# A change to a kernel

A Trainium2 kernel in raw Bass. Each change is traced through the code before it is run; then its result is given, and at the end why.

## The inputs

From the reference program:

~~~python
D_MODEL = 1024
BATCH = 1
SEQ = 512
DEPTH = 1
CHUNK = 64
D_MIX = D_MODEL
D_SSM = D_MIX // 2
D_ATT = D_MIX - D_SSM
SSM_GROUP = 16
N_SSM_GROUPS = D_SSM // SSM_GROUP
SSM_STATE = 64
HEAD_DIM = 64
N_HEADS = D_ATT // HEAD_DIM
LEFT_CHUNKS = 8
BAND = (LEFT_CHUNKS + 1) * CHUNK
MAX_REL = 128
D_FF = -(-8 * D_MODEL // (3 * 256)) * 256
D_IN = D_SSM + 3 * D_ATT
EPS = 1e-6
DT_MIN = 1e-3
DT_MAX = 1e-1
DEPTH_2 = 4
N_MIXERS = 3
SB_HEAD_DIM = 128
SB_HEADS = D_MODEL // SB_HEAD_DIM
DIFF_HALF_DIM = 128
DIFF_HEADS = D_MODEL // (2 * DIFF_HALF_DIM)
MEM_HEAD_DIM = 64
MEM_HEADS = 4
MEM_LEN = 256
MEM_WIDTH = MEM_HEADS * MEM_HEAD_DIM
MIX_WIDTH = D_MODEL
IN_WIDTH = 3 * MIX_WIDTH + MEM_WIDTH
OUT_IN_WIDTH = MIX_WIDTH + MEM_WIDTH
CONV_WIDTH = 3
D_FF_2 = -(-8 * D_MODEL // (3 * 256)) * 256
BLOCK_Q = 128
N_DIFF = (DEPTH_2 + 1) // 3
N_CONV = DEPTH_2 // 3
NORM_EPS = 1e-6
HEAD_NORM_EPS = 1e-5
LAMBDA_STD = 0.1
_drawn_inputs = setup_inputs
def setup_inputs(seed=0):
    out = dict(first_inputs(seed))
    for name, value in second_inputs(seed + 1).items():
        if name != "x":
            out[name + "_2"] = value
    return out
def setup_inputs(seed=0):
    import zlib
    import numpy as np
    out = dict(_drawn_inputs(seed))
    spreads = {}
    factors = {'ssm_lam_re': 8.0,
     'ssm_b_glu': 6.737,
     'lam_k1_2': 8.0,
     'g_diff_head_2': 4.678,
     'g_mem_2': 8.0,
     'g_final_2': 2.741}
    for name, (base, spread) in spreads.items():
        noise = np.random.default_rng([zlib.crc32(name.encode()), seed]).standard_normal(out[name].shape)
        drawn = base * np.exp(spread * noise) if base else spread * noise
        out[name] = __import__('jax').numpy.asarray(drawn.astype(out[name].dtype))
    for name, factor in factors.items():
        out[name] = (out[name] * factor).astype(out[name].dtype)
    return out
~~~

## The kernel

This version passes the check below. Parts that the changes do not touch are left out, as marked.

~~~python
import math
from contextlib import ExitStack
import concourse.bass as bass
from concourse import mybir
F32 = mybir.dt.float32
F32R = mybir.dt.float32r
ALU = mybir.AluOpType
ACT = mybir.ActivationFunctionType
AX = mybir.AxisListType
P = 128
T = 512
TT = T // P
D = 1024
KD = D // P
FF = 2816
KF = FF // P
DS = 512
GRP, HG, NS = 32, 16, 64
# ... lines 19 to 21 left out
NL = 4
NH2, DH2 = 8, 128
MEM, MH, MD = 256, 4, 64
WIN2 = 3 * D + MH * MD
KO = (D + MH * MD) // P
BANK = 512
UNIT = 2048
NEG, BIG = -1e30, 3e38
EPS, HEPS = 1e-6, 1e-5
U_IN1, U_GLU, U_OUT1 = 0, 8, 9
U_GU1 = U_OUT1 + 4
# ... lines 33 to 39 stand in the diff
ZQ = {0: 0, 2: 128, 3: 512, 1: 1024}
ZW = 1280
def wk(j):
    return T - P * j
def wq(i):
# ... lines 45 to 47 left out
C_CONV = 126
# ... lines 49 to 60 left out
def loop(eng, n, body, peel=1):
    for i in range(peel):
        body(i)
    if n > peel:
        with eng.Fori(peel, n) as i:
            body(i)
def build(nc, A, out, ext_dram):
    with ExitStack() as ctx:
        sems = {}
        def S(name):
            if name not in sems:
                sems[name] = ctx.enter_context(nc.semaphore(name))
            return sems[name]
        top = [1152]
        def at(name, offset, shape, dt=F32):
            return nc.alloc_sbuf_tensor_at(name, shape, dt, offset=offset)
        def place(nbytes):
            o = top[0]
            top[0] += (nbytes + 31) // 32 * 32
            return o
        x = at("x", place(KD * T * 4), [P, KD, T])
        H0 = place(2 * KD * T * 4)
        hh = at("hh", H0, [P, KD, T], F32R)
        hl = at("hl", H0 + KD * T * 4, [P, KD, T], F32R)
        A0 = place(KF * 2 * T * 4)
        act2 = at("act2", A0, [P, KF, 2, T], F32R)
        raw = at("raw", place(2 * UNIT * 4), [P, 2, UNIT])
        whi = at("whi", place(2 * UNIT * 4), [P, 2, UNIT], F32R)
        wlo = at("wlo", place(2 * UNIT * 4), [P, 2, UNIT], F32R)
        KV0 = place(2 * NL * 2 * MEM * 4)
        km = at("km", KV0, [P, NL, 2, MEM])
        vm = at("vm", KV0 + NL * 2 * MEM * 4, [P, NL, 2, MEM])
        GS0 = place(2 * T * 4)
        gs = at("gs", GS0, [P, 2, T])
        mq = at("mq", GS0, [P, 2, T])
        US0 = place(2 * T * 4)
# ... lines 97 to 103 stand in the diff
        negones = at("negones", place(P * 4), [P, P], F32R)
        mask = at("mask", place(P * 4), [P, P])
        cap = at("cap", place(P * 4), [P, P])
        cols = at("cols", place(152 * 4), [P, 152])
        rstdc = at("rstdc", place(TT * 4), [P, TT])
        sd = at("sd", place(TT * 4), [P, TT])
        epsc = at("epsc", place(4), [P, 1])
        hepsc = at("hepsc", place(4), [P, 1])
        mx = at("mx", place(32), [P, 2, 4])
        ngm = at("ngm", place(2 * 16), [P, 2, 4])
        sums = at("sums", place(2 * 16), [P, 2, 4])
        rec = at("rec", place(2 * 16), [P, 2, 4])
# ... lines 116 to 132 left out
        q2 = at("q2", QKV2, [P, 8, T])
        k2 = at("k2", QKV2 + 16384, [P, 8, T])
        v2 = at("v2", QKV2 + 32768, [P, TT, D])
        vf = at("vf", QKV2 + 32768, [P, 8, T])
# ... lines 137 to 140 left out
        ps = ctx.enter_context(nc.psum_tensor("ps", [P, 8 * BANK], F32))
        def bank(b, w=BANK, off=0):
            return ps[:, b * BANK + off:b * BANK + off + w]
        def col(c, n=1):
            return cols[:, c:c + n]
# ... lines 146 to 151 left out
        w_in2 = [A["w_in_2"][l].rearrange("(k p) n -> p k n", p=P) for l in range(NL)]
# ... lines 153 to 157 left out
        hi_made, lo_made, unit_used = S("hi_made"), S("lo_made"), S("unit_used")
        acc_free = S("acc_free")
# ... lines 160 to 163 left out
        mix_hi, mix_ready = S("mix_hi"), S("mix_ready")
        const_step, const_ready = S("const_step"), S("const_ready")
        G_GU1, G_KV, G_L0 = 8, 30, 38
        def g_in(l):
            return G_L0 + 35 * l
        def g_gu(l):
# ... lines 170 to 175 stand in the diff
        rows_a = at("rows_a", KV0 + 8192, [P, P])
        rows_b = at("rows_b", KV0 + 8192 + 512, [P, P])
        rows_s = at("rows_s", KV0 + 8192 + 1024, [P, 3, P])
        craw = at("craw", KV0 + 8192 + 2560, [P, 2, 4, 2, NS])
        ext = at("ext", H0 + 32768 - 2560, [P, 640])
        ldt = at("ldt", KV0 + 8192 + 6656, [P, 2])
        bt = at("bt", GS0, [P, 4, 2, P])
        ct = at("ct", US0, [P, ST, 2, 32])
        pbuf = [at(f"pbuf{i}", H0 + 5120 * i, [P, ZW]) for i in range(2)]
# ... lines 185 to 193 left out
        gl = at("gl", H0 + 8192, [P, 4, T], F32R)
        sig = at("sig", H0 + 16384, [P, 4, T])
        ze = at("ze", H0, [P, ZW])
        zu = at("zu", H0 + 5120, [P, ZW])
        uh = [at(f"uh{i}", H0 + 10240 + 10240 * i, [P, ZW], F32R) for i in range(2)]
        ul = [at(f"ul{i}", H0 + 15360 + 10240 * i, [P, ZW], F32R) for i in range(2)]
        az = [at(f"az{i}", H0 + 10240 + 10240 * i, [P, ZW]) for i in range(2)]
        osq = [at(f"osq{i}", H0 + 20480 + 2048 * i, [P, T]) for i in range(2)]
        dbias = at("dbias", H0 + 24576, [P, T])
# ... lines 203 to 212 stand in the diff
        def bcl(ap2, n):
            m = ap2.shape[1]
            return ap2.rearrange("p (m a) -> p m a", a=1).broadcast_to([P, m, n])
        n_small = [0]
        LAMBDA_INIT = 0.8 - 0.6 * math.exp(-0.3)
        block = ctx.enter_context(nc.Block())
        @block.sync
        def _(sp):
            sp.dma_start(xtok[:, :, :], A["x"][0].rearrange("(t p) d -> p t d", p=P)).then_inc(S("x_loaded"), 16)
            def load(slot, kn, cn, src, need):
                dst = raw[:, slot, 0:kn * cn].rearrange("p (k n) -> p k n", n=cn)
                if need is not None:
                    sp.wait_ge(lo_made, need)
                sp.dma_start(dst, src).then_inc(loaded[slot], 16)
            def pair_loop(n, u0, kn, cn, src_of, peel=0, per=2):
                def turn(i):
                    where, need = [], []
                    for j in range(per):
                        w, k0, kk, c0, step = src_of(j)
                        where.append((w, k0, kk, c0 + step * i if isinstance(i, int) else sp.snap(i * step + c0)))
                        u = u0 + j
                        if isinstance(i, int):
                            v = u + per * i - 1
                            need.append(v if v > 0 else None)
                        else:
                            need.append(sp.snap(i * per + (u - 1)))
                    for j in range(per):
                        w, k0, kk, off = where[j]
                        load((u0 + j) % 2, kk, cn, w[:, k0:k0 + kk, bass.ds(off, cn)], need[j])
                loop(sp, n, turn, peel)
# ... lines 243 to 248 left out
            load(U_GLU % 2, 4, 512, w_glu[:, 0:4, :], U_GLU - 1)
            pair_loop(2, U_OUT1, KD, 256, lambda j: (w_out1, 0, KD, 256 * j, 512))
            def memory():
                sp.wait_ge(S("mix_ready"), 8)
                sp.dma_start(mtok[:, :, :], A["mem_2"][0].rearrange("(t p) d -> p t d", p=P)).then_inc(S("mem_loaded"), 16)
            swiglu(U_GU1, w_g1, 0, w_u1, 0, w_d1, memory)
            for l in range(NL):
                for j in range(2):
                    u = U_KV + 2 * l + j
# ... lines 258 to 265 stand in the diff
                sp.wait_ge(S("out_tile"), 2 * (t + 1))
                sp.dma_start(out[P * t:P * t + P, :], otok[:, t, :]).then_inc(S("stored"), 16)
            sp.wait_ge(S("stored"), 16 * TT)
        @block.gpsimd
        def _(pool):
            g = nc.gpsimd
            g.memset(ident[:, :], 0.0).then_inc(const_step, 1)
# ... lines 273 to 297 left out
            for t in range(ST + 1):
                if t < ST:
# ... lines 300 to 302 left out
                    g.tensor_tensor(sx[0][:, :], sm[0][:, :], sm[1][:, :], ALU.add).then_inc(S("ssm_x"), 1)
# ... lines 304 to 315 left out
        def _(act):
# ... lines 317 to 349 left out
            def ahead(u0, i=0, per=0, j=0):
                v = u0 + j + 2
                if isinstance(i, int):
                    v += per * i
                    if v < UNITS:
                        high(v % 2, 16 * (v // 2 + 1), v - 1)
                else:
                    high(v % 2, i * (8 * per) + 16 * (v // 2 + 1), i * per + (v - 1))
            def residual(r, tiles=range(KD)):
                for t in tiles:
                    n = KD * r + t
                    act.wait_ge(x_new, n + 1)
                    if has_h(r):
                        a.activation(hh[:, t, :], x[:, t, :], ACT.Identity,
                                     scale=col(gain_col(r) + t)).then_inc(h_hi, 1)
# ... lines 365 to 403 left out
            def hankel(h):
                src = bass.AP(tensor=ext_dram.tensor, offset=640 * h, ap=[[1, P], [1, T]])
# ... lines 406 to 417 left out
            for t in range(NH1 + 1):
                if t < NH1:
# ... lines 420 to 423 left out
                    for i in range(4):
                        z = pbuf[t % 2][:, ZQ[i]:ZQ[i] + wq(i)]
                        a.activation(z, z, ACT.Exp, bias=ngm[:, t % 2, i:i + 1],
                                     accum_out=sums[:, t % 2, i:i + 1]).then_inc(S("a1_exp"), 1)
# ... lines 428 to 438 left out
            for c in range(4):
                if c < 3:
                    act.wait_ge(S("glu_done"), c + 1)
                else:
                    act.wait_ge(unit_used, U_GLU + 1)
                a.activation(sig[:, c, :], bank(c), ACT.Sigmoid, bias=col(C_BGLU + c)).then_inc(S("sig"), 1)
            def half_norm(n, src):
                for c in range(4):
# ... lines 447 to 453 left out
                    a.activation(sqb[:, m % 2, :], src[:, c, :], ACT.Square).then_inc(S("hn_sq"), 1)
                act.wait_ge(S("hn_ssum"), n + 1)
                a.activation(rstd[:, :], bank(6), ACT.Sqrt, bias=epsc[:, :], scale=1.0 / DS).then_inc(S("hn_sd"), 1)
                for c in range(4):
                    m = 4 * n + c
                    act.wait_ge(S("hn_y"), m + 1)
                    slot = (4 if n == 0 else 0) + c
                    a.activation(act2[:, slot, 0, :], src[:, c, :], ACT.Copy).then_inc(mix_hi, 1)
# ... lines 462 to 466 left out
            def memory_norm():
                act.wait_ge(S("mem_loaded"), 16)
                for t in range(2):
                    a.activation(gs[:, :, :].rearrange("p a n -> p (a n)"), mtok[:, t, :], ACT.Square,
                                 accum_out=sums[:, 0, t:t + 1]).then_inc(S("mem_sq"), 1)
                    act.wait_ge(S("mem_sq"), t + 1)
                a.activation(rec[:, 0, 0:2], sums[:, 0, 0:2], ACT.Sqrt, bias=epsc[:, :], scale=1.0 / D).then_inc(S("mem_sd"), 1)
            swiglu(0, U_GU1, G_GU1, 1, memory_norm)
            for k in range(KD):
                act.wait_ge(S("mem_tr"), k + 1)
                a.activation(mh[:, k, :], bank(k, MEM), ACT.Identity, scale=col(C_MEM + k)).then_inc(S("mem_hi"), 1)
            norm(2)
# ... lines 479 to 499 stand in the diff
                    z = ps[:, 3 * BANK * (t % 2):3 * BANK * (t % 2) + ZW]
                    if t < NH2:
                        act.wait_ge(S("k_z"), n + 1)
                        if t:
# ... lines 504 to 506 left out
                        a.activation(ze[:, :], ze[:, :], ACT.Exp, scale=-1.0).then_inc(S("k_e"), 1)
                        act.wait_ge(S("k_e"), 3 * n + 2)
                        a.activation(ze[:, :], ze[:, :], ACT.Ln, bias=1.0).then_inc(S("k_e"), 1)
                    if 1 <= t <= NH2:
                        act.wait_ge(S("k_cap"), 2 * n)
                        a.activation(az[(t - 1) % 2][:, :], ps[:, 3 * BANK * ((t - 1) % 2):3 * BANK * ((t - 1) % 2) + ZW], ACT.Exp).then_inc(S("k_a"), 1)
                    if t < NH2:
# ... lines 514 to 516 left out
                        a.activation(uh[t % 2][:, :], zu[:, :], ACT.Copy).then_inc(S("k_uh"), 1)
                    if t >= 2:
                        act.wait_ge(S("k_o"), n - 1)
                        a.activation(act2[:, t - 2, 0, :], bank(6 + t % 2), ACT.Copy).then_inc(mix_hi, 1)
            def differential():
                act.wait_ge(S("d_lamsum"), 1)
                a.activation(lam[:, 2:4], bank(3, 2), ACT.Exp).then_inc(S("d_lamexp"), 1)
                for hd in range(4):
                    for c in range(2):
                        m = 2 * hd + c
                        act.wait_ge(S("d_ngm"), m + 1)
                        for i in range(4):
                            z = pbuf[c][:, ZQ[i]:ZQ[i] + wq(i)]
                            a.activation(z, z, ACT.Exp, bias=ngm[:, c, i:i + 1],
                                         accum_out=sums[:, c, i:i + 1]).then_inc(S("d_exp"), 1)
                    act.wait_ge(S("d_tr"), hd + 1)
                    a.activation(ptb[0][:, :], ps[:, 3 * BANK:3 * BANK + ZW], ACT.Copy).then_inc(S("d_pt"), 1)
                    act.wait_ge(S("d_pv"), hd + 1)
                    for d in range(2):
                        a.activation(osq[d][:, :], bank(6 + d), ACT.Square).then_inc(S("d_sq"), 1)
                    act.wait_ge(S("d_ssum"), hd + 1)
                    a.activation(ors[:, :], bank(3), ACT.Sqrt, bias=hepsc[:, :], scale=1.0 / 256).then_inc(S("d_sd"), 1)
# ... lines 539 to 566 stand in the diff
                    residual(4 + 2 * l, (2 * p, 2 * p + 1))
                swiglu(1 + l, u0 + L_GU, g_gu(l), 4 + 2 * l)
            norm(11)
            for t in range(TT):
                for d in range(2):
                    n = 2 * t + d
                    act.wait_ge(S("out_tr"), n + 1)
                    a.activation(otok[:, t, 512 * d:512 * d + 512], bank(n % 4), ACT.Copy).then_inc(S("out_tile"), 1)
        @block.vector
        def _(dve):
            v = nc.vector
            chain = [0]
            def link(ins):
                chain[0] += 1
                ins.then_inc(S("vec_chain"), 1)
                dve.wait_ge(S("vec_chain"), chain[0])
            def residual(r, wait, src, mode):
                def finish(t):
                    if has_h(r):
                        hn = KD * h_index(r) + t
                        dve.wait_ge(h_hi, hn + 1)
                        if r == 0 and t == 6:
                            dve.wait_ge(S("ext_stored"), 16)
                        v.scalar_tensor_tensor(out=hl[:, t, :], in0=x[:, t, :], scalar=col(gain_col(r) + t),
                                               in1=hh[:, t, :].bitcast(F32), op0=ALU.mult,
                                               op1=ALU.subtract).then_inc(h_ready, 1)
                def add_square(t):
                    n = KD * r + t
                    dve.wait_ge(sq_ready, n + 1)
                    if t == 0:
                        v.tensor_copy(sqacc[:, :], sqb[:, n % 2, :]).then_inc(sq_summed, 1)
                    else:
                        dve.wait_ge(sq_summed, n)
                        v.tensor_tensor(sqacc[:, :], sqacc[:, :], sqb[:, n % 2, :], ALU.add).then_inc(sq_summed, 1)
# ... lines 601 to 625 left out
            def swiglu(s, u0, gc, r):
                def turn(i):
# ... lines 628 to 643 left out
                    at_ = 2 * i if isinstance(i, int) else i * 2
# ... lines 645 to 703 left out
            for r in range(2):
                for c in range(4):
                    src = ps[:, (2 + r) * BANK + P * c:(2 + r) * BANK + P * c + P].rearrange("p (j g h) -> p j g h", j=4, g=2)
                    for gi in range(2):
                        rows = slice(NS * gi, NS * gi + NS)
# ... lines 709 to 738 left out
            def out_pair(g, dst, scale=1.0):
                src = ps[:, 2 * BANK * (g % 2):2 * BANK * (g % 2) + 2 * BANK].rearrange("p (a n) -> p a n", a=2)
                v.scalar_tensor_tensor(out=dst, in0=src, scalar=scale, in1=bc(rstd[:, :], 2),
                                       op0=ALU.mult, op1=ALU.mult).then_inc(acc_free, 1)
            def out_tokens(par, dst):
                src = ps[:, 2 * BANK * par:2 * BANK * par + 2 * BANK].rearrange("p (t n) -> p t n", t=TT)
                v.tensor_tensor(dst, src, bcl(rstdc[:, :], 256), ALU.mult).then_inc(acc_free, 1)
            def input_matrix():
# ... lines 747 to 764 left out
                for r in range(2):
                    link(v.tensor_tensor(t1, braw[:, r, :, :], bcl(pr(12), HG), ALU.mult))
                    link(v.tensor_tensor(t2, braw[:, 1 - r, :, :], bcl(pr(13), HG), ALU.mult))
                    for gi in range(2):
                        rows = slice(NS * gi, NS * gi + NS)
# ... lines 770 to 848 left out
            def half_norm(n, src, g, slot0):
                for c in range(4):
                    m = 4 * n + c
                    if n == 1:
                        dve.wait_ge(S("sig"), c + 1)
                        v.tensor_tensor(src[:, c, :], src[:, c, :], sig[:, c, :], ALU.mult).then_inc(S("y_gated"), 1)
                    dve.wait_ge(S("hn_sq"), m + 1)
                    if c == 0:
                        v.tensor_copy(sqacc[:, :], sqb[:, m % 2, :]).then_inc(S("hn_sum"), 1)
                    else:
                        dve.wait_ge(S("hn_sum"), m)
                        v.tensor_tensor(sqacc[:, :], sqacc[:, :], sqb[:, m % 2, :], ALU.add).then_inc(S("hn_sum"), 1)
# ... lines 861 to 865 left out
                for c in range(4):
                    m = 4 * n + c
                    dve.wait_ge(mix_hi, m + 1)
                    v.tensor_tensor(act2[:, slot0 + c, 1, :], src[:, c, :], act2[:, slot0 + c, 0, :].bitcast(F32),
                                    ALU.subtract).then_inc(mix_ready, 1)
            half_norm(0, ya, C_ATT, 4)
            half_norm(1, yu, C_SSM, 0)
            residual(1, lambda t: dve.wait_ge(unit_used, U_OUT1 + t // 2 + 1) if t % 2 else dve.wait_ge(resid_done, t // 2 + 1), lambda t: bank((4 + t) % 8), "add")
# ... lines 874 to 876 left out
            for t in range(2):
                v.tensor_scalar(mtok[:, t, :], mtok[:, t, :], rec[:, 1, t:t + 1], None, ALU.mult).then_inc(S("mem_scaled"), 1)
            residual(2, lambda t: down_tile(U_DN1, 4, t), lambda t: bank(t), "add")
# ... lines 880 to 886 left out
            def kv_turn(i):
                for j in range(2):
                    dve.wait_ge(unit_used, U_KV + 2 * i + j + 1 if isinstance(i, int) else i * 2 + (U_KV + j + 1))
                    src = ps[:, 2 * BANK * j:2 * BANK * j + 2 * BANK].rearrange("p (a n) -> p a n", a=2)[:, :, 0:MEM]
                    dst = (km, vm)[j][:, bass.ds(i, 1), :, :].rearrange("p o a n -> p (o a) n")
                    v.tensor_scalar(dst, src, 1.0, None, ALU.mult).then_inc(acc_free, 1)
            loop(dve, NL, kv_turn, peel=0)
# ... lines 894 to 916 stand in the diff
                    if 1 <= t <= NH2:
                        z = ps[:, 3 * BANK * ((t - 1) % 2):3 * BANK * ((t - 1) % 2) + 3 * BANK]
                        dve.wait_ge(S("k_cum"), n)
                        z3 = z.rearrange("p (b n) -> p b n", b=3)[:, :, 0:P]
                        v.tensor_tensor(z3, z3, bc(cap[:, :], 3), ALU.min).then_inc(S("k_cap"), 1)
                        v.tensor_tensor(z[:, ZK[3]:ZK[3] + P], z[:, ZK[3]:ZK[3] + P], cap[:, :], ALU.min).then_inc(S("k_cap"), 1)
                    if t < NH2:
                        z = ps[:, 3 * BANK * (t % 2):3 * BANK * (t % 2) + ZW]
# ... lines 925 to 927 left out
                        v.scalar_tensor_tensor(out=zu[:, :], in0=z, scalar=0.0, in1=ze[:, :], op0=ALU.max,
                                               op1=ALU.add).then_inc(S("k_u"), 1)
# ... lines 930 to 938 left out
            def differential(m0):
                for c in range(2):
                    v.tensor_tensor(lam[:, c:c + 1], col(C_LAM + 2 * c), col(C_LAM + 2 * c + 1), ALU.mult).then_inc(S("d_lam"), 1)
# ... lines 942 to 950 left out
                for hd in range(4):
# ... lines 952 to 954 left out
                    for c in range(2):
                        m = 2 * hd + c
                        dve.wait_ge(S("d_z"), m + 1)
                        for i in range(4):
                            v.tensor_tensor(pbuf[c][:, ZQ[i]:ZQ[i] + wq(i)], ps[:, ZQ[i]:ZQ[i] + wq(i)],
                                            dbias[:, T - wq(i):T], ALU.add).then_inc(S("d_s"), 1)
                        for i in range(4):
                            dve.wait_ge(S("d_s"), 4 * m + i + 1)
                            v.tensor_reduce(mx[:, c, i:i + 1], pbuf[c][:, ZQ[i]:ZQ[i] + wq(i)], AX.X, ALU.max).then_inc(S("d_mx"), 1)
                        dve.wait_ge(S("d_mx"), 4 * (m + 1))
                        v.tensor_scalar(ngm[:, c, :], mx[:, c, :], -1.0, None, ALU.mult).then_inc(S("d_ngm"), 1)
# ... lines 966 to 969 left out
                    for i in range(4):
                        z = pbuf[0][:, ZQ[i]:ZQ[i] + wq(i)]
                        v.tensor_scalar(z, z, rec[:, 0, i:i + 1], None, ALU.mult).then_inc(S("d_p"), 1)
                    for i in range(4):
                        z = slice(ZQ[i], ZQ[i] + wq(i))
                        dve.wait_ge(S("d_p"), 8 * hd + i + 1)
                        v.scalar_tensor_tensor(out=pbuf[0][:, z], in0=pbuf[1][:, z], scalar=rec[:, 1, i:i + 1],
                                               in1=pbuf[0][:, z], op0=ALU.mult, op1=ALU.add).then_inc(S("d_p"), 1)
                        if i == 3:
                            dve.wait_ge(S("d_p"), 8 * hd + 8)
                    dve.wait_ge(S("d_sd"), hd + 1)
                    link(v.reciprocal(ors[:, :], ors[:, :]))
                    for d in range(2):
                        v.scalar_tensor_tensor(out=us[:, d, :], in0=bank(6 + d), scalar=gdiff[:, d:d + 1], in1=ors[:, :],
# ... lines 984 to 1032 stand in the diff
                residual(r + 1, lambda t: down_tile(u0 + L_DN, 10 * (l + 1) + 4, t), lambda t: bank(t), "add")
            norm(11)
            dve.wait_ge(rstd_ready, 36)
            for t in range(KD):
                v.scalar_tensor_tensor(out=x[:, t, :], in0=x[:, t, :], scalar=col(C_FIN2 + t), in1=rstd[:, :],
                                       op0=ALU.mult, op1=ALU.mult).then_inc(S("out_scaled"), 1)
        @block.tensor
        def _(pe):
            mm, tr = nc.tensor.matmul, nc.tensor.transpose
# ... lines 1042 to 1045 left out
            def unit_ready(u, i=0, per=0):
                pe.wait_ge(lo_made, u + 1 + per * i if isinstance(i, int) else i * per + (u + 1))
            def feature_tiles(slot, banks, xh, xl, kn=KD, n=2, k0=0, first=True, last=True, gate=None, outer_k=True, ks=None):
                ends = {}
                ks = range(kn) if ks is None else ks
                order = [(k, c) for k in ks for c in range(n)] if outer_k else [(k, c) for c in range(n) for k in ks]
                for k, c in order:
                    if gate is not None and c == 0:
                        gate(k)
                    w = slice(k * P * n + P * c, k * P * n + P * c + P)
                    ends[c] = three(banks(c), whi[:, slot, w], wlo[:, slot, w], xh(k0 + k), xl(k0 + k),
                                    first and k == 0, last and k == kn - 1)
                return ends
            def token_tiles(slot, par, th, tl, n=TT, step=256):
                for t in range(n):
                    dst = ps[:, 2 * BANK * par + step * t:2 * BANK * par + step * t + 256]
                    for k in range(KD):
                        hs, ls = th[:, k, P * t:P * t + P], tl[:, k, P * t:P * t + P]
                        w = slice(256 * k, 256 * k + 256)
                        mm(dst, hs, whi[:, slot, w], start=k == 0, stop=False, skip_group_check=True)
                        mm(dst, ls, whi[:, slot, w], start=False, stop=False, skip_group_check=True)
                        e = mm(dst, hs, wlo[:, slot, w], start=False, stop=k == KD - 1, skip_group_check=True)
                return e
            XH, XL = (lambda k: hh[:, k, :]), (lambda k: hl[:, k, :])
            AH, AL = (lambda k: act2[:, k, 0, :]), (lambda k: act2[:, k, 1, :])
            def norm_sum(r, b=6):
                pe.wait_ge(sq_summed, KD * (r + 1))
# ... lines 1073 to 1128 left out
            for t in range(NH1 + 2):
                if t < NH1:
                    h, f, rows = t, t // 2, slice(64 * (t % 2), 64 * (t % 2) + 64)
# ... lines 1132 to 1151 left out
                if t >= 2:
                    h = t - 2
                    f, r0 = h // 2, 64 * (h % 2)
# ... lines 1155 to 1161 left out
            def y_out(i):
                pe.wait_ge(S("ssm_y"), 2 * i + 2)
                c, j = i // 4, i % 4
                dst = ps[32 * j:32 * j + 32, (4 + c) * BANK:(5 + c) * BANK]
# ... lines 1166 to 1168 left out
            for i in range(ST + 2):
                if i < ST:
                    c, rows = i // 4, slice(32 * (i % 4), 32 * (i % 4) + 32)
# ... lines 1172 to 1197 left out
            def swiglu(s, u0, gc, r):
                first_turn(r, u0, 4, 0)
                with pe.Fori(1, FF // 256) as i:
                    for j in range(2):
                        unit_ready(u0 + j, i, 2)
                        pe.wait_ge(acc_free, i * 2 + (gc + j - 1))
                        feature_tiles((u0 + j) % 2, lambda c: bank(4 + 2 * j + c), XH, XL)[1].then_inc(unit_used, 1)
                def down(i):
                    for j in range(6):
                        slot = (u0 + 22 + j) % 2
# ... lines 1208 to 1216 left out
                        ends[3].then_inc(unit_used, 1)
# ... lines 1218 to 1221 left out
            for k in range(KD):
                pe.wait_ge(x_new, 2 * KD + k + 1)
# ... lines 1224 to 1226 left out
            pe.wait_ge(S("mem_ready"), KD)
            norm_sum(2)
            norm_row(2)
            def kv(i):
                for j in range(2):
                    unit_ready(U_KV + j, i, 2)
                    if not (isinstance(i, int) and i == 0):
                        pe.wait_ge(acc_free, G_KV + 2 * i + j - 1 if isinstance(i, int) else i * 2 + (G_KV + j - 1))
                    slot = (U_KV + j) % 2
                    if j == 0:
                        e = feature_tiles(slot, lambda c: bank(c, MEM), lambda k: mh[:, k, :], lambda k: ml[:, k, :])[1]
                    else:
                        e = token_tiles(slot, 1, mh, ml, n=2, step=BANK)
# ... lines 1240 to 1279 stand in the diff
                    if t < NH2:
                        base = 3 * BANK * (t % 2)
                        if t >= 2:
                            pe.wait_ge(S("k_a"), n - 1)
                        elif t == 0:
                            pe.wait_ge(mix_ready, m0 + 2)
                        for j in (0, 1, 3, 2):
                            e = mm(ps[:, base + ZK[j]:base + ZK[j] + wk(j)], k2[:, t, P * j:P * j + P], q2[:, t, P * j:T],
# ... lines 1288 to 1299 left out
                    if t >= 2:
                        h = t - 2
                        pe.wait_ge(S("k_a"), n - 1)
                        if h >= 2:
                            pe.wait_ge(mix_ready, m0 + 2 + h - 1)
# ... lines 1305 to 1308 left out
            def differential(m0):
                pe.wait_ge(S("d_lam"), 2)
                pe.wait_ge(mix_ready, m0 + 2)
                mm(bank(3, 2), ones[:, :], lam[:, 0:2], start=True, stop=True).then_inc(S("d_lamsum"), 1)
                pe.wait_ge(S("d_lamexp"), 1)
                for hd in range(4):
# ... lines 1315 to 1331 left out
                    for d in range(2):
                        for j in range(4):
                            e = mm(bank(6 + d, T - P * j, P * j), v2[:, j, 256 * hd + P * d:256 * hd + P * d + P],
                                   ptb[0][:, ZK[j]:ZK[j] + wk(j)], start=j == 0, stop=j == 3, skip_group_check=True)
                    e.then_inc(S("d_pv"), 1)
                    pe.wait_ge(S("d_sq"), 2 * hd + 2)
                    mm(bank(3), ones[:, :], osq[0][:, :], start=True, stop=False)
                    mm(bank(3), ones[:, :], osq[1][:, :], start=False, stop=True).then_inc(S("d_ssum"), 1)
                    pe.wait_ge(S("d_sd"), hd + 1)
# ... lines 1341 to 1371 stand in the diff
                        if j:
                            ends[0].then_inc(resid_done, 1)
                        ends[1].then_inc(unit_used, 1)
                for half in range(2):
                    loop(pe, 2, lambda i: out_proj(half, i), peel=0)
                swiglu(1 + l, u0 + L_GU, g_gu(l), 4 + 2 * l)
            norm_sum(11)
            norm_row(11)
            pe.wait_ge(S("out_scaled"), KD)
# ... lines 1381 to 1395 left out
def kernel(**inputs):
# ... lines 1397 to 1407 left out
    ext_dram = nc.dram_tensor("bias_rows", (NH1, 640), _mybir.dt.float32, kind="Internal").ap()
# ... lines 1409 to 1411 left out
~~~

## The check

Each version is built for the chip and then run in the instruction-level simulator with its race detector on. The run must end, and the outputs must be finite and agree with the reference within bounds. A version can fail by a data race, a semaphore race, a deadlock, NaN or inf, wrong values, a read of memory that it has not written, or a refusal by the build. The simulator fills memory that was never written with NaN and refuses most reads of bytes that still belong to an earlier tile.

## Change 1, to the kernel above

~~~diff
--- before.py
+++ after.py
@@ -33,7 +33,7 @@
 U_DN1 = U_GU1 + 2 * (FF // 256)
 U_KV = U_DN1 + 12
 U_L0 = U_KV + 2 * NL
-L_QK, L_V, L_MQ, L_O, L_GU, L_DN = 0, 8, 12, 13, 21, 43
+L_V, L_O, L_GU, L_DN = 9, 13, 21, 43
 PER_LAYER = 55
 UNITS = U_L0 + NL * PER_LAYER
 ZK = {0: 0, 1: 512, 3: 896, 2: 1024}
@@ -97,7 +97,8 @@
         us = at("us", US0, [P, 2, T])
         rstd = at("rstd", place(T * 4), [P, T])
         sqacc = at("sqacc", place(T * 4), [P, T])
-        sqb = at("sqb", place(2 * T * 4), [P, 2, T])
+        SQB0 = place(2 * T * 4)
+        sqb = at("sqb", SQB0, [P, 2, T])
         ident = at("ident", place(P * 4), [P, P])
         ones = at("ones", place(P * 4), [P, P])
         negtri = at("negtri", place(P * 4), [P, P], F32R)
@@ -170,6 +171,9 @@
             return g_in(l) + 13
         def u_layer(l):
             return U_L0 + PER_LAYER * l
+        def mix_index(l, slot):
+            order = (0, 1, 8, 2, 3, 9, 4, 5, 6, 7) if l == 2 else (8, 9, 0, 1, 2, 3, 4, 5, 6, 7)
+            return 8 + 10 * l + order.index(slot)
         braw = at("braw", QKV1 + 16384, [P, 2, ST, HG])
         bpre = at("bpre", QKV1 + 16384 + 2048, [P, 2, ST, 32])
         prep = at("prep", place(20 * ST * 4), [P, 20, ST])
@@ -203,10 +207,10 @@
         dist = at("dist", H0 + 26624, [P, T])
         dneg = at("dneg", H0 + 28672, [P, T])
         ors = at("ors", H0 + 30720, [P, T])
-        mp = [at(f"mp{i}", H0 + 4096 * i, [P, 4, MEM]) for i in range(2)]
-        mt = [at(f"mt{i}", H0 + 8192 + 4096 * i, [P, 2, T]) for i in range(2)]
-        cv = at("cv", H0, [P, T + 2])
-        cy = [at(f"cy{i}", H0 + 4096 + 2048 * i, [P, T]) for i in range(2)]
+        mp = at("mp", A0 + 4 * 2 * T * 4, [P, 4, MEM])
+        mt = at("mt", A0 + 5 * 2 * T * 4, [P, 2, T])
+        cv = at("cv", SQB0, [P, T + 2])
+        cy = [at(f"cy{i}", US0 + 2048 * i, [P, T]) for i in range(2)]
         def bc(ap2, n):
             m = ap2.shape[1]
             return ap2.rearrange("p (a m) -> p a m", a=1).broadcast_to([P, n, m])
@@ -258,8 +262,11 @@
                     load(u % 2, KD, 256, w_kv2[l][:, :, 256 * j:256 * j + 256], u - 1)
             for l in range(NL):
                 u0 = u_layer(l)
-                pair_loop(6, u0, KD, 256, lambda j: (w_in2[l], 0, KD, 256 * j, 512))
-                load((u0 + L_MQ) % 2, KD, 256, w_in2[l][:, :, 3 * D:3 * D + 256], u0 + L_MQ - 1)
+                load(u0 % 2, KD, 256, w_in2[l][:, :, 3 * D:3 * D + 256], u0 - 1)
+                if l == 2:
+                    pair_loop(2, u0 + 1, KD, 256, lambda j: (w_in2[l], 0, KD, D * (j % 3) + 256 * (j // 3), 512), per=6)
+                else:
+                    pair_loop(6, u0 + 1, KD, 256, lambda j: (w_in2[l], 0, KD, 256 * j, 512))
                 pair_loop(4, u0 + L_O, 5, 256, lambda j: (w_o2[l], 5 * j, 5, 0, 256))
                 swiglu(u0 + L_GU, w_f2[l], 0, w_f2[l], FF, w_d2[l])
             for t in range(TT):
@@ -479,21 +486,24 @@
             residual(3)
             for u in range(8):
                 ahead(U_KV + u)
-            def memory_attention(l):
-                for h in range(MH + 1):
-                    n = MH * l + h
-                    if h < MH:
-                        act.wait_ge(S("m_ngm"), n + 1)
-                        for i in range(4):
-                            a.activation(mp[h % 2][:, i, :], ps[:, MEM * i + 1024 * (h % 2):MEM * (i + 1) + 1024 * (h % 2)],
-                                         ACT.Exp, bias=ngm[:, h % 2, i:i + 1], scale=MD ** -0.5,
-                                         accum_out=sums[:, h % 2, i:i + 1]).then_inc(S("m_exp"), 1)
-                    if h:
-                        act.wait_ge(S("m_tr"), n)
-                        a.activation(mt[(h - 1) % 2][:, :, :], ps[:, 4 * BANK:6 * BANK].rearrange("p (a n) -> p a n", a=2), ACT.Copy).then_inc(S("m_pt"), 1)
-                for f in range(2):
+            def memory_step(l, n):
+                if n in (6, 10):
+                    f = (n - 6) // 4
                     act.wait_ge(S("m_pv"), MH * l + 2 * f + 2)
                     a.activation(act2[:, 8 + f, 0, :], bank(6 + f), ACT.Copy).then_inc(mix_hi, 1)
+                if n % 2 == 0 and 2 <= n <= 8:
+                    m = MH * l + (n - 2) // 2
+                    act.wait_ge(S("m_ngm"), m + 1)
+                    for i in range(4):
+                        a.activation(mp[:, i, :], ps[:, 4 * BANK + MEM * i:4 * BANK + MEM * (i + 1)],
+                                     ACT.Exp, bias=ngm[:, 0, i:i + 1], scale=MD ** -0.5,
+                                     accum_out=sums[:, 0, i:i + 1]).then_inc(S("m_exp"), 1)
+                if n % 2 and 3 <= n <= 9:
+                    m = MH * l + (n - 3) // 2
+                    act.wait_ge(S("m_tr"), m + 1)
+                    if m:
+                        act.wait_ge(S("m_pv"), m)
+                    a.activation(mt[:, :, :], ps[:, 4 * BANK:6 * BANK].rearrange("p (a n) -> p a n", a=2), ACT.Copy).then_inc(S("m_pt"), 1)
             def stick(idx):
                 for t in range(NH2 + 2):
                     n = NH2 * idx + t
@@ -539,28 +549,27 @@
                     for d in range(2):
                         act.wait_ge(S("d_on"), 2 * hd + d + 1)
                         a.activation(act2[:, 2 * hd + d, 0, :], us[:, d, :], ACT.Copy).then_inc(mix_hi, 1)
-            def conv():
-                for t in range(8):
-                    act.wait_ge(S("c_y"), t + 1)
-                    a.activation(act2[:, t, 0, :], cy[t % 2][:, :], ACT.Copy).then_inc(mix_hi, 1)
+            def conv_step(n):
+                if n in (4, 7, 10, 13):
+                    for t in (2 * ((n - 4) // 3), 2 * ((n - 4) // 3) + 1):
+                        act.wait_ge(S("c_y"), t + 1)
+                        a.activation(act2[:, t, 0, :], cy[t % 2][:, :], ACT.Copy).then_inc(mix_hi, 1)
             for l in range(NL):
                 u0 = u_layer(l)
                 norm(3 + 2 * l)
-                for j in range(2):
-                    ahead(u0, 0, 2, j)
-                if l in (0, 3):
-                    a.preload_act_table_set("natural_log_exp_and_others")
-                with act.Fori(1, 6) as i:
-                    for j in range(2):
-                        ahead(u0, i, 2, j)
-                ahead(u0 + L_MQ)
-                memory_attention(l)
+                for n in range(L_O):
+                    ahead(u0 + n)
+                    if n == 0 and l in (0, 3):
+                        a.preload_act_table_set("natural_log_exp_and_others")
+                    memory_step(l, n)
+                    if l == 2:
+                        conv_step(n)
                 if l in (0, 3):
                     stick(l // 3)
                 elif l == 1:
                     differential()
                 else:
-                    conv()
+                    conv_step(L_O)
                 for p in range(4):
                     for j in range(2):
                         ahead(u0 + L_O, p, 2, j)
@@ -894,23 +903,19 @@
             def mix_low(slot, src, n):
                 dve.wait_ge(mix_hi, n + 1)
                 v.tensor_tensor(act2[:, slot, 1, :], src, act2[:, slot, 0, :].bitcast(F32), ALU.subtract).then_inc(mix_ready, 1)
-            def memory_attention(l, m0):
-                def finish(h):
-                    n = MH * l + h
-                    dve.wait_ge(S("m_exp"), 4 * (n + 1))
-                    link(v.reciprocal(rec[:, h % 2, :], sums[:, h % 2, :]))
-                    v.tensor_tensor(mp[h % 2][:, :, :], mp[h % 2][:, :, :], bcl(rec[:, h % 2, :], MEM), ALU.mult).then_inc(S("m_p"), 1)
-                for h in range(MH + 1):
-                    n = MH * l + h
-                    if h < MH:
-                        dve.wait_ge(S("m_z"), n + 1)
-                        src = ps[:, 1024 * (h % 2):1024 * (h % 2) + 1024].rearrange("p (i n) -> p i n", i=4)
-                        link(v.tensor_reduce(mx[:, h % 2, :], src, AX.X, ALU.max))
-                        v.tensor_scalar(ngm[:, h % 2, :], mx[:, h % 2, :], -(MD ** -0.5), None, ALU.mult).then_inc(S("m_ngm"), 1)
-                    if h:
-                        finish(h - 1)
-                for f in range(2):
-                    mix_low(8 + f, bank(6 + f), m0 + f)
+            def memory_step(l, n):
+                if n in (6, 10):
+                    f = (n - 6) // 4
+                    mix_low(8 + f, bank(6 + f), mix_index(l, 8 + f))
+                if n % 2 == 0 and 2 <= n <= 8:
+                    m = MH * l + (n - 2) // 2
+                    dve.wait_ge(S("m_z"), m + 1)
+                    src = ps[:, 4 * BANK:6 * BANK].rearrange("p (i n) -> p i n", i=4)
+                    link(v.tensor_reduce(mx[:, 0, :], src, AX.X, ALU.max))
+                    v.tensor_scalar(ngm[:, 0, :], mx[:, 0, :], -(MD ** -0.5), None, ALU.mult).then_inc(S("m_ngm"), 1)
+                    dve.wait_ge(S("m_exp"), 4 * (m + 1))
+                    link(v.reciprocal(rec[:, 0, :], sums[:, 0, :]))
+                    v.tensor_tensor(mp[:, :, :], mp[:, :, :], bcl(rec[:, 0, :], MEM), ALU.mult).then_inc(S("m_p"), 1)
             def stick(idx, m0):
                 for t in range(NH2 + 2):
                     n = NH2 * idx + t
@@ -984,49 +989,50 @@
                                                op0=ALU.mult, op1=ALU.mult).then_inc(S("d_on"), 1)
                     for d in range(2):
                         mix_low(2 * hd + d, us[:, d, :], m0 + 2 + 2 * hd + d)
-            def conv(m0):
-                link(v.memset(cv[:, 0:2], 0.0))
-                for t in range(8):
-                    link(v.tensor_tensor(cv[:, 2:T + 2], k2[:, t, :], vf[:, t, :], ALU.mult))
-                    y = cy[t % 2][:, :]
-                    if t >= 2:
-                        dve.wait_ge(mix_hi, m0 + 2 + t - 1)
-                    link(v.tensor_scalar(y, cv[:, 2:T + 2], col(C_CONV + 16 + t), None, ALU.mult))
-                    link(v.scalar_tensor_tensor(out=y, in0=cv[:, 1:T + 1], scalar=col(C_CONV + 8 + t), in1=y,
-                                                op0=ALU.mult, op1=ALU.add))
-                    link(v.scalar_tensor_tensor(out=y, in0=cv[:, 0:T], scalar=col(C_CONV + t), in1=y,
-                                                op0=ALU.mult, op1=ALU.add))
-                    v.tensor_tensor(y, y, q2[:, t, :], ALU.mult).then_inc(S("c_y"), 1)
-                    mix_low(t, y, m0 + 2 + t)
+            def conv_step(n):
+                if n in (4, 7, 10, 13):
+                    for t in (2 * ((n - 4) // 3), 2 * ((n - 4) // 3) + 1):
+                        mix_low(t, cy[t % 2][:, :], mix_index(2, t))
+                if n in (3, 6, 9, 12):
+                    for t in (2 * (n // 3) - 2, 2 * (n // 3) - 1):
+                        if t:
+                            dve.wait_ge(S("c_y"), t)
+                        if t >= 2:
+                            dve.wait_ge(mix_ready, mix_index(2, t - 2) + 1)
+                        else:
+                            link(v.memset(cv[:, 0:2], 0.0))
+                        link(v.tensor_tensor(cv[:, 2:T + 2], k2[:, t, :], vf[:, t, :], ALU.mult))
+                        y = cy[t % 2][:, :]
+                        link(v.tensor_scalar(y, cv[:, 2:T + 2], col(C_CONV + 16 + t), None, ALU.mult))
+                        link(v.scalar_tensor_tensor(out=y, in0=cv[:, 1:T + 1], scalar=col(C_CONV + 8 + t), in1=y,
+                                                    op0=ALU.mult, op1=ALU.add))
+                        link(v.scalar_tensor_tensor(out=y, in0=cv[:, 0:T], scalar=col(C_CONV + t), in1=y,
+                                                    op0=ALU.mult, op1=ALU.add))
+                        v.tensor_tensor(y, y, q2[:, t, :], ALU.mult).then_inc(S("c_y"), 1)
             for l in range(NL):
                 u0 = u_layer(l)
                 norm(3 + 2 * l)
                 dve.wait_ge(rstd_ready, 3 * (4 + 2 * l))
                 scale = 1.0 if l == 2 else DH2 ** -0.5
-                def qk_turn(i, dst, g, sc):
-                    for j in range(2):
-                        dve.wait_ge(unit_used, g + 2 * i + j + 1 if isinstance(i, int) else i * 2 + (g + j + 1))
-                        at_ = 4 * i + 2 * j if isinstance(i, int) else i * 4 + 2 * j
-                        out_pair(j, dst[:, bass.ds(at_, 2), :], sc)
-                loop(dve, 2, lambda i: qk_turn(i, q2, u0, scale), peel=0)
-                loop(dve, 2, lambda i: qk_turn(i, k2, u0 + 4, 1.0), peel=0)
-                if l == 2:
-                    loop(dve, 2, lambda i: qk_turn(i, vf, u0 + L_V, 1.0), peel=0)
-                else:
-                    with dve.Fori(0, 2) as i:
-                        for j in range(2):
-                            dve.wait_ge(unit_used, i * 2 + (u0 + L_V + j + 1))
-                            out_tokens(j, v2[:, :, bass.ds(i * 512 + 256 * j, 256)])
-                dve.wait_ge(unit_used, u0 + L_O)
-                out_pair(0, mq[:, :, :])
                 m0 = 8 + 10 * l
-                memory_attention(l, m0)
+                for n in range(L_O):
+                    dve.wait_ge(unit_used, u0 + n + 1)
+                    stream, p = divmod(n - 1, 4) if l != 2 else ((n - 1) % 3, (n - 1) // 3)
+                    if n == 0:
+                        out_pair(0, mq[:, :, :])
+                    elif stream == 2 and l != 2:
+                        out_tokens(n % 2, v2[:, :, 256 * p:256 * p + 256])
+                    else:
+                        out_pair(n % 2, (q2, k2, vf)[stream][:, 2 * p:2 * p + 2, :], 1.0 if stream else scale)
+                    memory_step(l, n)
+                    if l == 2:
+                        conv_step(n)
                 if l in (0, 3):
                     stick(l // 3, m0)
                 elif l == 1:
                     differential(m0)
                 else:
-                    conv(m0)
+                    conv_step(L_O)
                 r = 4 + 2 * l
                 residual(r, lambda t: dve.wait_ge(unit_used, u0 + L_O + 2 * (t // 2) + 2) if t % 2 else dve.wait_ge(resid_done, 10 * (l + 1) + t // 2 + 1), lambda t: bank((4 + t) % 8), "add")
                 swiglu(1 + l, u0 + L_GU, g_gu(l), r)
@@ -1240,40 +1246,30 @@
                     e.then_inc(unit_used, 1)
             loop(pe, NL, kv, peel=1)
             pe.wait_ge(acc_free, G_L0)
-            def memory_attention(l):
-                def z(h):
-                    n, f, rows = MH * l + h, h // 2, slice(64 * (h % 2), 64 * (h % 2) + 64)
-                    if h >= 2:
-                        pe.wait_ge(S("m_exp"), 4 * (n - 1))
+            def memory_step(l, n):
+                if n % 2 == 0 and 4 <= n <= 10:
+                    h = (n - 4) // 2
+                    f, r0 = h // 2, 64 * (h % 2)
+                    pe.wait_ge(S("m_pt"), MH * l + h + 1)
+                    for j in range(2):
+                        e = mm(ps[r0:r0 + 64, (6 + f) * BANK:(7 + f) * BANK], vm[:, l, j, MD * h:MD * h + MD],
+                               mt[:, j, :], start=j == 0, stop=j == 1, skip_group_check=True)
+                    e.then_inc(S("m_pv"), 1)
+                if n % 2 == 0 and 2 <= n <= 8:
+                    h = (n - 2) // 2
+                    f, rows = h // 2, slice(64 * (h % 2), 64 * (h % 2) + 64)
                     for i in range(4):
-                        o = 1024 * (h % 2) + MEM * i
+                        o = 4 * BANK + MEM * i
                         e = mm(ps[:, o:o + MEM], mq[rows, f, P * i:P * i + P], km[rows, l, f, :], start=i % 2 == 0,
                                stop=True, skip_group_check=True)
                     e.then_inc(S("m_z"), 1)
-                def t_(h):
-                    n = MH * l + h
-                    pe.wait_ge(S("m_p"), n + 1)
-                    if h:
-                        pe.wait_ge(S("m_pt"), n)
+                if n % 2 and 3 <= n <= 9:
+                    h = (n - 3) // 2
+                    pe.wait_ge(S("m_p"), MH * l + h + 1)
                     for j in range(2):
                         for i in range(4):
-                            e = tr(bank(4 + j, P, P * i), mp[h % 2][:, i, P * j:P * j + P], ident[:, :])
+                            e = tr(bank(4 + j, P, P * i), mp[:, i, P * j:P * j + P], ident[:, :])
                     e.then_inc(S("m_tr"), 1)
-                def pv(h):
-                    n, f, r0 = MH * l + h, h // 2, 64 * (h % 2)
-                    pe.wait_ge(S("m_pt"), n + 1)
-                    for j in range(2):
-                        e = mm(ps[r0:r0 + 64, (6 + f) * BANK:(7 + f) * BANK], vm[:, l, j, MD * h:MD * h + MD],
-                               mt[h % 2][:, j, :], start=j == 0, stop=j == 1, skip_group_check=True)
-                    e.then_inc(S("m_pv"), 1)
-                pe.wait_ge(acc_free, g_in(l) + 13)
-                for h in range(MH + 2):
-                    if h < MH:
-                        z(h)
-                    if 1 <= h <= MH:
-                        t_(h - 1)
-                    if h >= 2:
-                        pv(h - 2)
             def stick(l, idx, m0):
                 for t in range(NH2 + 2):
                     n = NH2 * idx + t
@@ -1341,31 +1337,27 @@
             for l in range(NL):
                 u0, g0, m0, r = u_layer(l), g_in(l), 8 + 10 * l, 3 + 2 * l
                 first_turn(r, u0, 0, 6)
-                with pe.Fori(1, 6 if l == 2 else 4) as i:
-                    for j in range(2):
-                        unit_ready(u0 + j, i, 2)
-                        pe.wait_ge(acc_free, i * 2 + (g0 + j - 1))
-                        feature_tiles((u0 + j) % 2, lambda c: bank(2 * j + c), XH, XL)[1].then_inc(unit_used, 1)
+                for n in range(2, L_O):
+                    unit_ready(u0 + n)
+                    pe.wait_ge(acc_free, g0 + n - 1)
+                    if l != 2 and n >= L_V:
+                        e = token_tiles((u0 + n) % 2, n % 2, hh, hl)
+                    else:
+                        e = feature_tiles((u0 + n) % 2, lambda c: bank(2 * (n % 2) + c), XH, XL)[1]
+                    e.then_inc(unit_used, 1)
+                    memory_step(l, n)
                 if l != 2:
-                    with pe.Fori(0, 2) as i:
-                        for j in range(2):
-                            unit_ready(u0 + L_V + j, i, 2)
-                            pe.wait_ge(acc_free, i * 2 + (g0 + 8 + j - 1))
-                            e = token_tiles((u0 + L_V + j) % 2, j, hh, hl)
-                            e.then_inc(unit_used, 1)
-                unit_ready(u0 + L_MQ)
-                pe.wait_ge(acc_free, g0 + 11)
-                e = feature_tiles((u0 + L_MQ) % 2, lambda c: bank(c), XH, XL)[1]
-                e.then_inc(unit_used, 1)
-                memory_attention(l)
+                    pe.wait_ge(acc_free, g0 + L_O)
                 if l in (0, 3):
                     stick(l, l // 3, m0)
                 elif l == 1:
                     differential(m0)
-                pe.wait_ge(mix_ready, m0 + 10)
+                pe.wait_ge(mix_ready, mix_index(l, 4) + 1)
                 def out_proj(half, i):
                     base = 2048 * (1 - half)
                     for j in range(2):
+                        if half == 0 and j == 1:
+                            pe.wait_ge(mix_ready, m0 + 10)
                         unit_ready(u0 + L_O + 4 * half + j, i, 2)
                         ends = feature_tiles((u0 + L_O + j) % 2, lambda c: ps[:, bass.ds(1024 * i + (base + 512 * c) if isinstance(i, int) else i * 1024 + (base + 512 * c), 512)],
                                              AH, AL, kn=5, k0=5 * j, first=j == 0, last=j == 1, outer_k=False)
~~~

### Trace

1. The hunks, in order.
 - Constants: `L_V` becomes 9, and `L_QK`, `L_MQ` go. Unit order per layer is now memory query (0), twelve projections (1..12), then `L_O` = 13.
 - `SQB0` names the offset of `sqb`; `mix_index` is added.
 - `mp`, `mt` become single buffers in `A0` at slots 4 and 5; `cv` lies on `sqb`, `cy` on `US0`.
 - SP: the unit order of the loads changes.
 - ACT: `memory_step`, `conv_step`, and an unrolled `ahead` loop.
 - DVE: the same steps, with outputs drained per unit.
 - PE: unrolled units; memory z and transposes in banks 4–5, pv in banks 6–7; waits before `out_proj`.

2. SP order. Unit u0 is loaded from column `3 * D` with need `u0 - 1`. For l != 2, `pair_loop(6, u0 + 1, ...)` gives column 256*j + 512*i, units u0+1..u0+12, and slot (u0+1+j)%2; per=2 keeps that parity. For l = 2, per=6 over 2 turns: j=0..5 gives D*(j%3)+256*(j//3), step 512. Unit u0+1+6i+j maps to stream (n-1)%3 and p=(n-1)//3: n=7 gives stream 0, p=2, column 512. This matches the `divmod` alternative on DVE. Need is u + per*i - 1, the same formula as before. Counts agree.

3. Does `cv` fit? `sqb` has 2*T*4 = 4096 bytes; `cv` needs 514*4 = 2056. `mp` is 4*256*4 = 4096 bytes, one act2 slot (2*T*4 = 4096), slot 4; `mt` is slot 5. Slots 4 and 5 are written by later mixer steps. Do q2, k2, v2 in `QKV2` overlap slots 4 and 5? The definition of `QKV2` is left out. act2 has 22 slots of 4096 = 90112 bytes; q2, k2, v2 take 49152, and slots 0..9 take 40960; 40960 + 49152 = 90112 exactly, so `QKV2` consistent with A0+40960 leaves slots 4 and 5 clear.

4. Memory pipeline on PE, by n. `first_turn(r, u0, 0, 6)` does units 0 and 1, with gate details unprinted. It uses bank arguments 0 and 6, the latter for the norm. n=2: unit 2 waits `acc_free, g0 + 1`: units before 0 are g0, so DVE has drained unit 0, meaning mq is ready. Then z(0) into banks 4–5.
 - n=3: tr(0) after `m_p` 1. `m_p` follows `m_exp` 4, so ACT has finished reading z and overwriting banks 4–5 is ordered.
 - n=4: pv(0) after `m_pt` 1, then z(1) into banks 4–5; `m_pt` 1 means ACT has copied the transposes out.
 - n=10: pv(3) after `m_pt` 4.
 Before z(0), who last used banks 4–7? Norm uses bank 6 and perhaps another bank. For l > 0, banks 4–5 held the previous layer's down output, drained by the residual before `x_new`, hence before the norm sum PE waits on. Bank 6 as rstd source: pv(0) at n=4 writes rows 0..63 of bank 6. DVE's drain of unit 0 follows `rstd_ready`, and `acc_free` at n=2 covers it. These close, subject to the left-out norm lines.

5. `rstdc`: `out_tokens` uses it, and `dve.wait_ge(rstd_ready, 3 * (4 + 2 * l))` still precedes all drains. No change.

6. DVE, by n. n=2: drains unit 2, waits `m_z` 1, reduces, writes `ngm`, waits `m_exp` 4, scales `mp`. PE's z(0) comes after unit 2's increment, needing only earlier drains. PE n=3 unit waits `acc_free` g0+2, i.e. units 0,1 drained; then `m_p` 1, which DVE gives at n=2. No cycle. ACT at n=2: `ahead(u0+2)` prepares unit u0+4 with `high(v % 2, 16*(v//2+1), v - 1)`. The `v - 1` argument is a wait for unit use: slot v%2 needs unit v-2 used, i.e. `unit_used` v-1 = u0+3, unit u0+2 used. PE unit 2 precedes z(0), so it is met. ACT n=3: unit u0+3 used, then `m_tr` 1. Good. Some engine must also produce `lo` for unit u0+4; which engine makes `lo_made` is not printed in this part, but the DVE hunk removes no such call, so it is elsewhere, consistent with gpsimd.

7. ACT exp at h: `ngm[:,0]`, `sums[:,0]`. Rewriting `ngm` for m=1 follows `m_exp` 4 waited by DVE at n=2. `sums` at m=1: ACT waits `m_ngm` 2, after DVE's link on the reciprocal. `mp` rewrite by exp at m=1 follows `m_ngm` 2, after z(1), after tr(0) on PE; PE z(1) follows pv(0) on queue, and pv(0) waited `m_pt` 1, after `m_tr` 1. Closed. `mt` rewrite waits `m_pv` m: closed.

8. Memory output and `mix_hi`. ACT at n=6 copies f=0 after `m_pv` MH*l+2: pv(1) is at PE n=6 ((6-4)/2=1). ACT order at n=6 is: wait pv(1), copy, then exp m=2. PE n=6: pv(1), then z(2). DVE at n=6: `mix_low` waits `mix_hi` index, then `m_z`. At n=10 pv(3): f=1, `m_pv` 4. Order of `mix_hi` for l=2: n=4 conv 0,1; n=6 slot 8; n=7 conv 2,3; n=10 slot 9 or conv 4,5? ACT calls `memory_step` before `conv_step`, so at n=10 slot 9 first. The list is (0,1,8,2,3,9,4,5,6,7). Match; DVE's calls are in the same order.

9. Bank conflict: PE's pv(2) writes bank 7 and pv(0..1) bank 6. At n=6 ACT copies bank 6 and DVE `mix_low(8, bank(6))` waits `mix_hi`, so both reads are serial. PE at n=8 writes bank 7. Does anything overwrite bank 6 before DVE's subtraction? For l=0/3 stick, banks 6–7 are gated: pv for stick at t=2, h=0 waits `k_a`, not `mix_ready`; but t=0 waits `mix_ready, m0 + 2`. Stick's z uses banks 0–2 and 3–5: bank 3 free by `acc_free, g0 + L_O`. For differential, `mix_ready, m0+2` precedes. Layer 2 has `out_proj` half 0 in base 2048, i.e. banks 4–7, gated by `mix_index(2,4)+1` = m0+7, which includes slot 9's entry at m0+6. Closed.

10. Out projection gate for l=2. `out_proj` j=0 covers k 0..4: slots 0..4, mix_index(2,4) = m0+6, wait m0+7. j=1 waits m0+10. For l != 2, mix_index(l,4)+1 = m0+7: slots 8,9,0..4. Good.
 Does l=2's half 1 use banks 0–3 undrained? Half 1 runs after `mix_ready` m0+10, given by DVE at n=13 after all drains. Closed.

11. Aliases for l=2. `cv` on `sqb`: the last ACT norm square and DVE `sqacc` read happened before `rstd_ready`; the residual after conv writes `sqb` only following j=1 of `out_proj`, which follows DVE's last conv. But does residual's ACT `Square` at r wait for it? It needs `x_new` from DVE, later in program. Closed. `cv[:, 0:2]` is set only when t = 0, in layer 2; for t=1 `if t:` waits `c_y` 1, then `else` re-zeroes. Fine. `cy` on `US0`: two tiles of 2048 fill `us` 4096; does `mq` share it? No, `mq` is on `GS0`. `ct` belongs to an early phase. `cy[t%2]` rewrite waits `mix_ready` of t-2, DVE's own read, which itself followed `mix_hi`. Closed.
 `act2` slots 4 and 5 with `mp`, `mt`: conv t=4,5 are written by ACT at n=10. `mt` is last read by pv(3) at PE n=10; ACT at n=10 has just waited `m_pv` MH*l+4 in `memory_step`. `mp` was last read by tr(3) before that. Closed. For stick and differential, slots 4,5 come later. Slots 0..3 at n=4,7 do not touch them.
 The initial `mp` write against the previous layer's act2 reads in its down projection: those finished before the last tile of the residual that feeds this norm. Closed.

12. Conv data: n=3 handles t=0,1, with units 1,2,3 = q2,k2,vf p=0 drained; the reads of drained outputs are on DVE in program order without an explicit wait on the write. 
 - n=3: `link(v.memset(...))` stands between the drain and the read, and DVE waits for an instruction issued after that drain.
 - n=6: `memory_step` has linked operations between.
 - n=9: the drain is `out_pair(1, vf[:, 4:6, :], 1.0)`, which increments only `acc_free`. `memory_step(2, 9)` issues nothing on DVE. `conv_step(9)` has t=4: `dve.wait_ge(S("c_y"), 4)` was met by n=6's work, and `mix_ready` ≥ `mix_index(2, 2) + 1` = m0+4 by n=7's `mix_low`. The next instruction reads `k2[:, 4, :]` and `vf[:, 4, :]`.
 Is there any wait for the drain's own completion? Neither semaphore value depends on it, and DVE never waits on `acc_free` here. The Trainium skill (VectorE: DVE Perf Modes) says the DRAIN does not make a same-engine read-after-write safe and that a semaphore or an intervening op is needed. The vf read directly follows its writer.
 - n=12 repeats it: t=6 waits `c_y` 6 and m0+7, both met by n=10, while unit 12 has just written `vf[:, 6:8, :]`.

13. Correction to step 11: the waits listed there order the reuse of `cy` and `cv`, but not the fresh `vf` read. The removed version began with the linked `memset` after all drains, so that link went with the old `conv`.

14. Weighing. Counts, banks, aliases and the `mix_index` order hold, and no cycle was found. The unordered access is the read of `vf` at n=9 and n=12 in layer 2, present on every schedule because it is program order on one engine with already met waits. The forecast is a data race reported there, even if the values might happen to come out right.

Verdict before the run: it fails with a data race (chance of passing: 8 in 100).

### Result

The version failed with a data race.

~~~text
RaceCondition: Single-core race (core 0)
READ(vf_96) without proper synchronization with prior op WRITE(vf_96) which is DVE instruction #1385, but this READ is only synchronized with DVE instructions through #1383.
Prior Instruction I-5255 : DVE TensorScalarPtr wait:S[unit_used]>=175 out=[dt.float32@vf_96_set+2048:[[4096, 128], [1, 1024]]] in=[dt.float32@ps_set+1024:[[4096, 128], [1, 1024]], 1, dt.float32@rstd_61_set:[[512, 128], [0, 2], [1, 512]]] op0=AluOpType.mult reverse0=False op1=AluOpType.mult reverse1=False apply_transpose=False is_tensor_scalar_addr=False is_scalar_tensor_tensor=True is_tensor_tensor_scan=False negate_second_output=False  update:S[acc_free]++1
Current Instruction I-5258 : DVE TensorTensor wait:S[mix_ready]>=32 out=[dt.float32@cv_153_set+2:[[514, 128], [1, 512]]] in=[dt.float32@k2_94_set+2048:[[4096, 128], [1, 512]], dt.float32@vf_96_set+2048:[[4096, 128], [1, 512]]] op=AluOpType.mult  update:S[vec_chain]++1
~~~

## Trying a fix

Step 12 found it. I-5255 waits `unit_used` 175 = 165 + 9 + 1, the n = 9 drain of `vf` (#1385); I-5258 reads it for t = 4, covered only through #1383. The drain raises `acc_free`, so the repair waits there; n = 12 needs it too.

~~~diff
--- before.py
+++ after.py
@@ -995,4 +995,5 @@
                         mix_low(t, cy[t % 2][:, :], mix_index(2, t))
                 if n in (3, 6, 9, 12):
+                    dve.wait_ge(acc_free, g_in(2) + n + 1)
                     for t in (2 * (n // 3) - 2, 2 * (n // 3) - 1):
                         if t:
~~~

PE's `g0 + n - 1` wait before unit n covers drains 0 to n - 2, so DVE's drain n brings `acc_free` to `g_in(2) + n + 1`. Waiting for that count before the products orders the `q2`, `k2` and `vf` writes at all four steps. The drain is already issued, so no cycle arises. A miscount from left-out increments, or a later race hidden by this one, remains possible; the printed orders argue against both. Chance of passing: 86 in 100.

The patched version passed the check.

The run confirms that waiting for `acc_free` at `g_in(2) + n + 1` closes the reported race; the patched version was not run on a chip. The patch cures the fault. The wait is redundant at n=3 and n=6, where linked operations already follow the drain. It gives up only letting the product follow its drain unwaited, and keeps the interleaving. The wait at n=12 was not tested alone.

## Why change 1 failed

The deciding rule, from the message and the Trainium skill's page "VectorE: DVE Perf Modes", is that DVE program order does not order a read after a write. The old `conv` began with a linked `memset` after every drain, which protected these reads. Harm on a chip is unclear: the page measured a copy reading the writer's tail as stale, while this read takes the first 512 of 1024 elements.

The trace in hindsight. The forecast before the first run was right. Step 12 decided it, naming the `vf` drain at n=9, the two waits already met, and the `k2`/`vf` product as reader.

Step 11 is false where it says `cv[:, 0:2]` "is set only when t = 0": the `else` serves every t below 2, so the `memset` runs for t=0 and t=1, as its next sentence then concedes.

Step 3 rests on the left-out `QKV2`, step 4 on unprinted `first_turn` and norm lines, and step 6 guesses gpsimd as the maker of `lo_made`, which is not printed. The patched version's pass supports the aliases and bank order.

The n=12 repeat in step 12 is not in the message but follows from the code, and the added wait covers it. Steps 12 and 14 miss a further operand there: `k2[:, 6:8, :]` is drained at n=11, and no linked operation follows before the product at n=12 reads `k2[:, 6, :]`. The wait at n=12, for 108+13 = 121, covers that drain too.

To carry over. When a block that ran after all drains is interleaved with them, check in each trip that the engine reading a drained tile waits on a completion at or after that drain, even when the same engine wrote it; waits left over for buffer reuse may already be met.
